# A change to a kernel

A Trainium2 kernel in Tile. Each change is traced through the code before it is run; then its result is given, and at the end why.

## The inputs

From the reference program:

~~~python
D_MODEL = 1024
BATCH = 1
SEQ = 512
DEPTH = 2
N_MIXERS = 2
N_CONV_LAYERS = (DEPTH + 1) // 2
N_MLA_LAYERS = DEPTH // 2
N_DENSE_LAYERS = (DEPTH + 1) // 2
N_MOE_LAYERS = DEPTH // 2
CONV_WIDTH = 3
N_HEADS = 8
QK_NOPE_DIM = 128
QK_ROPE_DIM = 64
QK_HEAD_DIM = QK_NOPE_DIM + QK_ROPE_DIM
V_HEAD_DIM = 128
Q_LORA_RANK = 384
KV_LORA_RANK = 256
ROPE_THETA = 10000.0
Q_BLOCK = 128
D_FF_DENSE = 2816
N_EXPERTS = 8
TOP_K = 2
D_FF_EXPERT = 2048
EPS = 1e-6
kernel_name = "hybrid_shortconv_mla_moe_trunk"
_drawn_inputs = setup_inputs
def setup_inputs(seed: int = 0) -> dict:
    key = jax.random.key(seed)
    ks = jax.random.split(key, 24)
    f32 = jnp.float32
    res_scale = (2 * DEPTH) ** -0.5
    def w(k, shape, fan_in, extra=1.0):
        return jax.random.normal(k, shape, f32) * (fan_in ** -0.5) * extra
    def gain(k, shape):
        return 1.0 + 0.02 * jax.random.normal(k, shape, f32)
    x = jax.random.normal(ks[0], (BATCH, SEQ, D_MODEL), f32)
    start = jax.random.randint(ks[1], (BATCH, 1), 0, 4096, dtype=jnp.int32)
    positions = (start + jnp.arange(SEQ, dtype=jnp.int32)[None, :]).astype(jnp.int32)
    return {
        "x": x,
        "positions": positions,
        "norm_mix": gain(ks[2], (DEPTH, D_MODEL)),
        "norm_ffn": gain(ks[3], (DEPTH, D_MODEL)),
        "conv_w_in": w(ks[4], (N_CONV_LAYERS, D_MODEL, 3 * D_MODEL), D_MODEL),
        "conv_w": w(ks[5], (N_CONV_LAYERS, CONV_WIDTH, D_MODEL), CONV_WIDTH),
        "conv_w_out": w(ks[6], (N_CONV_LAYERS, D_MODEL, D_MODEL), D_MODEL, res_scale),
        "mla_w_down": w(ks[7], (N_MLA_LAYERS, D_MODEL, Q_LORA_RANK + KV_LORA_RANK + QK_ROPE_DIM), D_MODEL),
        "mla_q_a_norm": gain(ks[8], (N_MLA_LAYERS, Q_LORA_RANK)),
        "mla_kv_a_norm": gain(ks[9], (N_MLA_LAYERS, KV_LORA_RANK)),
        "mla_w_uq": w(ks[10], (N_MLA_LAYERS, Q_LORA_RANK, N_HEADS * QK_HEAD_DIM), Q_LORA_RANK),
        "mla_w_ukv": w(ks[11], (N_MLA_LAYERS, KV_LORA_RANK, N_HEADS * (QK_NOPE_DIM + V_HEAD_DIM)), KV_LORA_RANK),
        "mla_q_norm": gain(ks[12], (N_MLA_LAYERS, QK_HEAD_DIM)),
        "mla_k_norm": gain(ks[13], (N_MLA_LAYERS, QK_HEAD_DIM)),
        "mla_w_o": w(ks[14], (N_MLA_LAYERS, N_HEADS * V_HEAD_DIM, D_MODEL), N_HEADS * V_HEAD_DIM, res_scale),
        "ffn_w_gate": w(ks[15], (N_DENSE_LAYERS, D_MODEL, D_FF_DENSE), D_MODEL),
        "ffn_w_up": w(ks[16], (N_DENSE_LAYERS, D_MODEL, D_FF_DENSE), D_MODEL),
        "ffn_w_down": w(ks[17], (N_DENSE_LAYERS, D_FF_DENSE, D_MODEL), D_FF_DENSE, res_scale),
        "moe_router": w(ks[18], (N_MOE_LAYERS, D_MODEL, N_EXPERTS), D_MODEL),
        "moe_w_gate": w(ks[19], (N_MOE_LAYERS, N_EXPERTS, D_MODEL, D_FF_EXPERT), D_MODEL),
        "moe_w_up": w(ks[20], (N_MOE_LAYERS, N_EXPERTS, D_MODEL, D_FF_EXPERT), D_MODEL),
        "moe_w_down": w(ks[21], (N_MOE_LAYERS, N_EXPERTS, D_FF_EXPERT, D_MODEL), D_FF_EXPERT, res_scale),
    }
def setup_inputs(seed=0):
    import zlib
    import numpy as np
    out = dict(_drawn_inputs(seed))
    spreads = {}
    factors = {'norm_ffn': 2.747,
     'mla_q_a_norm': 8.0,
     'mla_kv_a_norm': 7.525,
     'mla_q_norm': 8.0,
     'mla_k_norm': 8.0}
    for name, (base, spread) in spreads.items():
        noise = np.random.default_rng([zlib.crc32(name.encode()), seed]).standard_normal(out[name].shape)
        drawn = base * np.exp(spread * noise) if base else spread * noise
        out[name] = __import__('jax').numpy.asarray(drawn.astype(out[name].dtype))
    for name, factor in factors.items():
        out[name] = (out[name] * factor).astype(out[name].dtype)
    return out
~~~

## The kernel

This version passes the check below. Parts that the changes do not touch are left out, as marked.

~~~python
import math
from contextlib import ExitStack
from itertools import chain
import concourse.bass as bass
import concourse.tile as tile
from concourse import mybir
from concourse.bass import ds
from concourse._compat import with_exitstack
F32 = mybir.dt.float32
F32R = mybir.dt.float32r
BF16 = mybir.dt.bfloat16
I32 = mybir.dt.int32
AF = mybir.ActivationFunctionType
ALU = mybir.AluOpType
AX = mybir.AxisListType
PSUM = bass.MemoryType.PSUM
DRAM = bass.MemoryType.DRAM
P = 128
T = 512
D = 1024
NB = D // P
TB = T // P
EPS = 1e-6
H = 8
NE = 8
CAP = 152
HC = CAP // 2
ROWS = 640
NF = 16
CW = 2176
NFS = 4
TW = 16
V_MIX0, V_FFN0, V_MIX1, V_FFN1 = 0, 8, 16, 24
V_CONV = 32
V_QA = 56
V_KVA = 59
V_QN = 61
V_KN = 62
NV = 63
class Stream:
    def __init__(self, nc, raw_pool, pool, chunks, ahead, raws):
        self.nc, self.raw_pool, self.pool, self.chunks = nc, raw_pool, pool, chunks
        self.ahead, self.raws = ahead, raws
        self.limit = self.raw_limit = len(chunks)
        self.n_raw = self.n_split = self.n_lo = 0
        self.raw, self.hi, self.lo = {}, {}, {}
        self.k, self.j, self.manual = -1, TW, False
        self.raw_0 = self.raws2 = 0
    def load(self, parts=None):
        src, w, _ = self.chunks[self.n_raw]
        wt = CW if self.chunks[self.n_raw][2] is F32R else w
        slot = (self.n_raw - self.raw_0) % (self.raws + self.raws2)
        pool, n = (self.raw_pool, self.raws) if slot < self.raws else (self.raw_pool2, self.raws2)
        t = pool.tile([P, wt], F32, name="w_raw", tag="w_raw", bufs=n)
        self.raw[self.n_raw] = t
        self.n_raw += 1
        if parts is None:
            self.nc.sync.dma_start(t[:, :w], src)
            return
        a = 0
        for n in parts:
            self.nc.sync.dma_start(t[:, a:a + n], src[:, a:a + n])
            a += n
            yield
    def split_hi(self):
        k = self.n_split
        _, w, lo_dt = self.chunks[k]
        wt = CW if lo_dt is F32R else w
        hi = self.pool.tile([P, wt], F32R, name="w_hi", tag="w_hi", bufs=self.ahead + 1)
        self.nc.scalar.copy(hi[:, :w], self.raw[k][:, :w])
        self.hi[k] = hi
        self.n_split += 1
    def split_lo(self):
        k = self.n_lo
        _, w, lo_dt = self.chunks[k]
        wt = CW if lo_dt is F32R else w
        lo = self.pool.tile([P, wt], lo_dt, name="w_lo", tag="w_lo", bufs=self.ahead + 1)
        self.nc.vector.tensor_tensor(lo[:, :w], self.raw.pop(k)[:, :w], self.hi[k][:, :w].bitcast(F32), ALU.subtract)
        self.lo[k] = lo
        self.n_lo += 1
    def split(self, parts=None):
        if parts is None:
            self.split_hi()
            self.split_lo()
            return
        k = self.n_split
        raw = self.raw.pop(k)
        hi = self.hi[k] = self.pool.tile([P, CW], F32R, name="w_hi", tag="w_hi", bufs=self.ahead + 1)
        lo = self.lo[k] = self.pool.tile([P, CW], F32R, name="w_lo", tag="w_lo", bufs=self.ahead + 1)
        self.n_split += 1
        self.n_lo += 1
        a = 0
        for n in parts:
            s = slice(a, a + n)
            self.nc.scalar.copy(hi[:, s], raw[:, s])
            self.nc.vector.tensor_tensor(lo[:, s], raw[:, s], hi[:, s].bitcast(F32), ALU.subtract)
            a += n
            yield
    def chunk(self):
        self.k += 1
        if self.manual:
            return self.hi[self.k], self.lo[self.k]
        while self.n_split < min(self.k + self.ahead + 1, self.limit):
            while self.n_raw < min(self.n_split + self.raws, self.raw_limit):
                list(self.load())
            list(self.split())
        self.hi.pop(self.k - 1, None)
        self.lo.pop(self.k - 1, None)
        return self.hi[self.k], self.lo[self.k]
    def block(self):
        if self.j == TW:
            self.chunk()
            self.j = 0
        s = slice(self.j * P, (self.j + 1) * P)
        self.j += 1
        return self.hi[self.k][:, s], self.lo[self.k][:, s]
class Blocks:
    def __init__(self, tiles):
        self.tiles = tiles
    def __getitem__(self, idx):
        return self.tiles[idx[1] // 4][idx[0], idx[1] % 4, idx[2]]
@with_exitstack
def hybrid_trunk_kernel(ctx, tc, xT_in, pos_in, vecs_in, rope_g, invf_in, ident_in, cst_in, info_in, dslot_in, gain_in,
                        tab_init, w_a, w_hp, w_o, router_in, w_moe, out):
    nc = tc.nc
    mm = nc.tensor.matmul
    act = nc.scalar.activation
    tt = nc.vector.tensor_tensor
    ts = nc.vector.tensor_scalar
    stt = nc.vector.scalar_tensor_tensor
    cpool = ctx.enter_context(tc.tile_pool(name="cpool", bufs=1))
    spool = ctx.enter_context(tc.tile_pool(name="spool", bufs=2))
    dram = ctx.enter_context(tc.tile_pool(name="dram", bufs=1, space=DRAM))
    NA = 52
    chunks = [(w_a[i], 2048, F32R) for i in range(NA)]
    for n in ("h0", "h1", "h2", "o0", "h3", "o1", "o2", "o3"):
        i = int(n[1])
        chunks.append((w_hp[i], 2176, F32R) if n[0] == "h" else (w_o[i], 2048, F32R))
    assert len(chunks) == NA + 8
    n_dense = len(chunks)
    chunks += [(w_moe[i], 2048, BF16) for i in range(NE * 24)]
    xctx, wctx = ExitStack(), ExitStack()
    def right(c, name):
        return c.enter_context(tc.tile_pool(name=name, bufs=1, side="right"))
    xT = right(ctx, "xtpool").tile([P, NB, T], F32, name="xT")
    xpool = right(xctx, "xpool")
    ws = Stream(nc, right(wctx, "rpool"), right(wctx, "wpool"), chunks, 1, 2)
    ws.limit = n_dense
    ws.raw_limit = n_dense
    vec = cpool.tile([P, NV], F32, name="vec")
    parts = [384] * 5 + [128], [256, 384, 384, 1024]
    first = chain(ws.load(parts[0]), ws.load(parts[1]))
    for kb in range(NB):
        next(first)
        if kb == 0:
            nc.sync.dma_start(vec, vecs_in)
        if kb == 5:
            next(first)
        nc.sync.dma_start(xT[:, kb, :], xT_in[:, kb, :])
    list(first)
    ident = cpool.tile([P, P], F32, name="ident")
    ones = cpool.tile([P, P], F32, name="ones")
    nc.vector.memset(ones, 1.0)
    mhalf = cpool.tile([P, 16], F32, name="mhalf")
    nc.vector.memset(mhalf, -0.5)
    ones_b = cpool.tile([P, P], BF16, name="ones_b")
    nc.vector.memset(ones_b, 1.0)
    ident_b = cpool.tile([P, P], BF16, name="ident_b")
    tri = cpool.tile([P, P], BF16, name="tri")
    mask_b = cpool.tile([P, P], BF16, name="mask_b")
    info = cpool.tile([P, TB, 3 + 3 * NE], BF16, name="info")
    rest = cpool.tile([P, 76 + CAP], F32, name="rest")
    dslot = cpool.tile([HC, 2], F32, name="dslot")
    rhl = cpool.tile([P, NB, 2 * NE], F32R, name="rhl")
    def constants(pool):
        nc.sync.dma_start(ident, ident_in)
        tri_f = pool.tile([P, P], F32, name="trif", bufs=1)
        nc.gpsimd.dma_start(tri_f, cst_in[:, 0:P])
        mask_f = pool.tile([P, P], F32, name="maskf", bufs=1)
        nc.gpsimd.dma_start(mask_f, cst_in[:, P:2 * P])
        rt = pool.tile([P, NB, NE], F32, name="rt", bufs=1)
        nc.gpsimd.dma_start(rt, router_in)
        inf = pool.tile([P, TB, 3], F32, name="inf", bufs=1)
        nc.gpsimd.dma_start(inf, info_in)
        nc.gpsimd.dma_start(rest, cst_in[:, 2 * P:])
        nc.gpsimd.dma_start(dslot, dslot_in)
        nc.vector.tensor_copy(tri, tri_f)
        nc.vector.tensor_copy(mask_b, mask_f)
        nc.vector.tensor_copy(ident_b, ident)
        nc.vector.tensor_copy(info[:, :, 0:3], inf)
        tt(rt, rt, vec[:, V_FFN1:V_FFN1 + NB][:, :, None].to_broadcast([P, NB, NE]), ALU.mult)
        nc.scalar.copy(rhl[:, :, 0:NE], rt)
        tt(rhl[:, :, NE:], rt, rhl[:, :, 0:NE].bitcast(F32), ALU.subtract)
        zero = pool.tile([P, T], F32, name="zero", tag="t1")
        nc.vector.memset(zero, 0.0)
        for i in range(2):
            nc.gpsimd.dma_start(out[T:T + P, i * T:(i + 1) * T], zero)
            nc.gpsimd.dma_start(out[T + P:T + CAP, i * T:(i + 1) * T], zero[0:CAP - P])
    def rsqrt_s(out_t, m):
        n = 1
        for d in m.shape[1:]:
            n *= d
        h = mhalf[:, 0:n]
        if len(m.shape) == 3:
            h = h.rearrange("p (a b) -> p a b", a=m.shape[1])
        nc.gpsimd.tensor_tensor(out_t, m, h, ALU.pow)
    def col(i):
        return vec[:, i:i + 1]
    def block3(ps, kc, n, xh, xl):
        wh, wl = ws.block()
        mm(ps, wh, xh[:, kc, :], start=kc == 0, stop=False)
        mm(ps, wh, xl[:, kc, :], start=False, stop=False)
        mm(ps, wl, xh[:, kc, :], start=False, stop=kc == n - 1)
    def row3(ps, n, xh, xl):
        for kc in range(n):
            block3(ps, kc, n, xh, xl)
    def rsqrt(out_t, m, tmp):
        nc.scalar.sqrt(out_t, m)
        nc.vector.reciprocal(out_t, out_t)
        tt(tmp, out_t, out_t, ALU.mult)
        tt(tmp, tmp, m, ALU.mult)
        ts(tmp, tmp, -0.5, 1.5, op0=ALU.mult, op1=ALU.add)
        tt(out_t, out_t, tmp, ALU.mult)
    def quarter(part, i, dt=F32R):
        return xpool.tile([P, 4, T], dt, name=f"x{part}{i}", tag=f"x{part}{i}")
    def arena(part):
        return Blocks([quarter(part, i) for i in range(2)])
    def new_xs():
        return arena("h"), arena("l"), xpool.tile([P, T], F32, name="acc")
    def sumsq(acc, kb, src, pool):
        if kb == 0:
            act(acc, src, AF.Square)
        else:
            sq = pool.tile([P, T], F32, name="sq", tag="sq")
            act(sq, src, AF.Square)
            tt(acc, acc, sq, ALU.add)
    def split_x(xs, kb, g, pool):
        xh, xl, acc = xs
        act(xh[:, kb, :], xT[:, kb, :], AF.Copy, scale=col(g + kb))
        stt(xl[:, kb, :], xT[:, kb, :], col(g + kb), xh[:, kb, :].bitcast(F32), op0=ALU.mult, op1=ALU.subtract)
        sumsq(acc, kb, xT[:, kb, :], pool)
    def tok_sums(ps, acc):
        for tb in range(TB):
            mm(ps[:, tb:tb + 1], acc[:, tb * P:(tb + 1) * P], ones[:, 0:1], start=True, stop=True)
    rctx = ExitStack()
    rope_pool = rctx.enter_context(tc.tile_pool(name="rope", bufs=1))
    with tc.tile_pool(name="dn", bufs=1) as dn, tc.tile_pool(name="dt", bufs=2) as dt, \
            tc.tile_pool(name="dps", bufs=8, space=PSUM) as dps:
        def psum():
            return dps.tile([P, T], F32, name="ps", tag="ps")
        def norm_bcast(acc):
            ps = psum()
            mm(ps, ones, acc, start=True, stop=True)
            m = dt.tile([P, T], F32, name="t1")
            ts(m, ps, 1.0 / D, EPS, op0=ALU.mult, op1=ALU.add)
            r = dt.tile([P, T], F32, name="rb")
            rsqrt(r, m, dt.tile([P, T], F32, name="t2"))
            return r
        warm = dt.tile([P, T], BF16, name="warm", bufs=1)
        nc.vector.memset(warm, 0.0)
        ps = psum()
        for i in range(10):
            mm(ps, warm[:, 0:P], warm, start=i == 0, stop=i == 9)
        xs = new_xs()
        rows0 = [psum() for _ in range(3)]
        first = chain(ws.split(parts[0]), ws.split(parts[1]))
        for kb in range(NB):
            next(first)
            if kb == 5:
                next(first)
            split_x(xs, kb, V_MIX0, dt)
            for ps in rows0:
                block3(ps, kb, NB, xs[0], xs[1])
        list(first)
        assert ws.k == 1 and ws.j == 8
        gh = dn.tile([P, 11, T], F32R, name="ah")
        gl = dn.tile([P, 11, T], F32R, name="al")
        vpad = [dn.tile([P, T + 2], F32, name=f"vp{i}") for i in range(2)]
        for t in vpad:
            nc.vector.memset(t[:, 0:2], 0.0)
        for i in range(NB):
            pc, pu, pb = rows0 if i == 0 else [psum() for _ in range(3)]
            if i:
                row3(pc, NB, xs[0], xs[1])
                row3(pu, NB, xs[0], xs[1])
                row3(pb, NB, xs[0], xs[1])
            if i == 0:
                r = norm_bcast(xs[2])
                r2 = dn.tile([P, T], F32, name="r2")
                tt(r2, r, r, ALU.mult)
            c = dt.tile([P, T], F32, name="t1")
            tt(c, pc, r2, ALU.mult)
            vp = vpad[i % 2]
            tt(vp[:, 2:], pu, c, ALU.mult)
            y = dt.tile([P, T], F32, name="t2")
            act(y, vp[:, 0:T], AF.Copy, scale=col(V_CONV + i))
            stt(y, vp[:, 1:T + 1], col(V_CONV + 8 + i), y, op0=ALU.mult, op1=ALU.add)
            stt(y, vp[:, 2:T + 2], col(V_CONV + 16 + i), y, op0=ALU.mult, op1=ALU.add)
            b = dt.tile([P, T], F32, name="t1")
            tt(b, pb, r, ALU.mult)
            tt(y, y, b, ALU.mult)
            nc.scalar.copy(gh[:, i, :], y)
            tt(gl[:, i, :], y, gh[:, i, :].bitcast(F32), ALU.subtract)
            if i == 1:
                tables = rope_tables(tc, rope_pool, dt, pos_in, invf_in, rope_g)
                constants(dt)
        xs = new_xs()
        for fo in range(NB):
            ps = psum()
            row3(ps, NB, gh, gl)
            tt(xT[:, fo, :], ps, xT[:, fo, :], ALU.add)
            split_x(xs, fo, V_FFN0, dt)
        for half in range(2):
            ah = dn.tile([P, 11, T], F32R, name="ah")
            al = dn.tile([P, 11, T], F32R, name="al")
            for f in range(11):
                pg, pu = psum(), psum()
                row3(pg, NB, xs[0], xs[1])
                row3(pu, NB, xs[0], xs[1])
                if half == 0 and f == 0:
                    r = norm_bcast(xs[2])
                g = dt.tile([P, T], F32, name="t1")
                tt(g, pg, r, ALU.mult)
                act(g, g, AF.Silu)
                u = dt.tile([P, T], F32, name="t2")
# ... lines 326 to 331 left out
            for fo in range(NB):
# ... lines 333 to 335 left out
                if half == 1:
                    split_x(xs, fo, V_MIX1, dt)
    mctx = ExitStack()
    mp = mctx.enter_context(tc.tile_pool(name="mp", bufs=1))
    mps = mctx.enter_context(tc.tile_pool(name="mps", bufs=1, space=PSUM))
    def psum(tag="fs"):
        return mps.tile([P, T], F32, name=tag, tag=tag, bufs=NFS if tag == "fs" else 8 - NFS)
    def small(shape, name, bufs=2):
        return spool.tile([P] + shape, F32, name=name, tag=f"s_{name}", bufs=bufs)
    m1ctx = ExitStack()
    mt = m1ctx.enter_context(tc.tile_pool(name="m1", bufs=2))
    ch = mp.tile([P, 5, T], F32R, name="ch")
    cl = mp.tile([P, 5, T], F32R, name="cl")
    acc_q = mt.tile([P, T], F32, name="acc_q", bufs=1)
    acc_kv = mt.tile([P, T], F32, name="acc_kv", bufs=1)
    m = cpool.tile([P, 12], F32, name="m12")
    rs = cpool.tile([P, 12], F32, name="rs12")
    r1sq = cpool.tile([P, 4], F32, name="r1sq")
    r1, s_cq, s_ckv = rs[:, 0:4], rs[:, 4:8], rs[:, 8:12]
    def down_row(i):
        ps = psum("ps")
        row3(ps, NB, xs[0], xs[1])
        g = V_QA + i
        act(ch[:, i, :], ps, AF.Copy, scale=col(g))
        sumsq(acc_q if i < 3 else acc_kv, i if i < 3 else i - 3, ps, mt)
        stt(cl[:, i, :], ps, col(g), ch[:, i, :].bitcast(F32), op0=ALU.mult, op1=ALU.subtract)
# ... lines 362 to 377 left out
    kr_raw = mt.tile([P, T], F32, name="kr_raw")
# ... lines 379 to 381 left out
    kr_t = mt.tile([P, TB, 64], F32, name="kr_t")
# ... lines 383 to 388 left out
    ssr = cpool.tile([P, 4], F32, name="ssr")
    junk = mt.tile([P, 192], F32, name="junk", bufs=1)
# ... lines 391 to 393 left out
    def rope(dst, src, tb4, nh, which):
        t = [tables[:, which, i, :, None, :].to_broadcast([P, TB, nh, 32]) for i in range(4)]
        a = mt.tile([P, TB, nh, 32], F32, name="ra", tag="ra", bufs=1)
        b = mt.tile([P, TB, nh, 32], F32, name="rb2", tag="rb2", bufs=1)
# ... lines 398 to 401 left out
        a = mt.tile([P, TB, nh, 32], F32, name="ra", tag="ra", bufs=1)
        b = mt.tile([P, TB, nh, 32], F32, name="rb2", tag="rb2", bufs=1)
# ... lines 404 to 406 left out
    kr = mp.tile([P, TB, 1, 64], F32, name="kr")
    rope(kr, kr_t[:, :, None, :], TB, 1, 1)
    def bc(ap, shape):
        return ap[:, :, None].to_broadcast(shape)
    def split_ps(hi, lo, ps, g=None):
        if g is None:
            nc.scalar.copy(hi, ps)
            tt(lo, ps, hi.bitcast(F32), ALU.subtract)
        else:
            act(hi, ps, AF.Copy, scale=g)
            stt(lo, ps, g, hi.bitcast(F32), op0=ALU.mult, op1=ALU.subtract)
# ... lines 418 to 420 left out
    sc2 = cpool.tile([P, 8], F32, name="sc2")
    tt(sc2, rs[:, 4:12], rs[:, 4:12], ALU.mult)
    m1ctx.close()
    mt = mctx.enter_context(tc.tile_pool(name="mt", bufs=2))
    o_ar = [quarter(part, 0) for part in "hl"]
    qk_ar = [quarter(part, 1) for part in "hl"]
    b8 = [P, TB, 2]
    class Pair:
        def __init__(s, hp):
            s.hp = hp
            s.n_h, s.n_o = (0, 1, 2, 4)[hp], (3, 5, 6, 7)[hp]
            s.o = [t[:, 2 * (hp % 2):2 * (hp % 2) + 2, :] for t in o_ar]
            s.qr = [t[:, hp % 2, :] for t in qk_ar]
            s.kr = [t[:, 2 + hp % 2, :] for t in qk_ar]
            s.qT, s.kT, s.pt = {}, {}, {}
        def begin(s):
            s.w = ws.hi[NA + s.n_h], ws.lo[NA + s.n_h]
            s.q_sb = mp.tile([P, TB, 2, 192], F32, name="q_sb")
            s.k_sb = mp.tile([P, TB, 2, P], F32, name="k_sb")
            s.v = [mt.tile([P, TB, 2, P], F32R, name=n) for n in ("vh", "vl")]
            s.ssq, s.ssk = small([TB, 2], "ssq"), small([TB, 2], "ssk")
        def proj_kv(s, tb, tag):
# ... lines 443 to 445 left out
            for kc in range(2):
                w_s = slice(1152 + kc * 512, 1152 + (kc + 1) * 512)
                mm(ps, ch[:, 3 + kc, t_s], wh[:, w_s], start=kc == 0, stop=False)
                mm(ps, ch[:, 3 + kc, t_s], wl[:, w_s], start=False, stop=False)
                mm(ps, cl[:, 3 + kc, t_s], wh[:, w_s], start=False, stop=kc == 1)
            pv = ps.rearrange("p (h k d) -> p h k d", h=2, k=2)
            nc.scalar.copy(s.k_sb[:, tb], pv[:, :, 0, :])
            for h in range(2):
                junk = mt.tile([P, 192], F32, name="junk", bufs=1)
                act(junk[:, 0:P], pv[:, h, 0, :], AF.Square, accum_out=s.ssk[:, tb, h:h + 1])
            split_ps(s.v[0][:, tb], s.v[1][:, tb], pv[:, :, 1, :], s_ckv[:, tb:tb + 1])
        def proj_q(s, tb, tag):
# ... lines 458 to 460 left out
            for kc in range(3):
                w_s = slice(kc * 384, (kc + 1) * 384)
                mm(ps[:, 0:384], ch[:, kc, t_s], wh[:, w_s], start=kc == 0, stop=False)
                mm(ps[:, 0:384], ch[:, kc, t_s], wl[:, w_s], start=False, stop=False)
                mm(ps[:, 0:384], cl[:, kc, t_s], wh[:, w_s], start=False, stop=kc == 2)
            nc.scalar.copy(s.q_sb[:, tb], ps[:, 0:384].rearrange("p (h d) -> p h d", h=2))
            for h in range(2):
                junk = mt.tile([P, 192], F32, name="junk", bufs=1)
                act(junk, ps[:, h * 192:(h + 1) * 192], AF.Square, accum_out=s.ssq[:, tb, h:h + 1])
        def k_scales(s):
# ... lines 471 to 478 left out
            s.krh = mp.tile([P, TB, 2, 64], F32, name="krh")
            for h in range(2):
                nc.gpsimd.tensor_tensor(s.krh[:, :, h, :], kr[:, :, 0, :],
                                        s_k[:, :, h:h + 1].to_broadcast([P, TB, 64]), ALU.mult)
            for h in range(2):
                nc.gpsimd.tensor_tensor(s.k_sb[:, :, h, :], s.k_sb[:, :, h, :],
                                        a_k[:, :, h:h + 1].to_broadcast([P, TB, P]), ALU.mult)
        def q_scales(s):
            s_q = small([TB, 2], "s_q")
            ssq = s.ssq
            s.qro = mp.tile([P, TB, 2, 64], F32, name="qro")
            rope(s.qro, s.q_sb[:, :, :, 128:192], TB, 2, 0)
            tt(ssq, ssq, bc(sc2[:, 0:4], b8), ALU.mult)
            ts(ssq, ssq, 1.0 / 192, EPS, op0=ALU.mult, op1=ALU.add)
            rsqrt_s(s_q, ssq)
            tt(s_q, s_q, bc(s_cq, b8), ALU.mult)
            ts(s_q, s_q, 192.0 ** -0.5, None, op0=ALU.mult)
            s.s_q = s_q
        def prepare(s, tag="fs"):
# ... lines 498 to 505 left out
            for h in range(2):
                s.qT[h] = [mt.tile([P, T], F32R, name=n) for n in ("qTh", "qTl")]
                s.kT[h] = [mt.tile([P, T], F32R, name=n) for n in ("kTh", "kTl")]
# ... lines 509 to 512 left out
        def transposed(s, dst, src, g):
            ps = psum()
            for tb in range(TB):
                nc.tensor.transpose(ps[:, tb * P:(tb + 1) * P], src(tb), ident)
            split_ps(dst[0], dst[1], ps, g)
        def scores(s, h, qb):
            if qb == 0:
                s.pt = [mp.tile([P, TB, T], F32R, name=n) for n in ("pth", "ptl")]
# ... lines 521 to 525 left out
            for a, b in ((0, 0), (0, 1), (1, 0)):
                mm(ps[:, 0:n], s.qT[h][a][:, q_s], s.kT[h][b][:, 0:n], start=i == 0, stop=False)
                i += 1
            for a, b in ((0, 0), (0, 1), (1, 0)):
                mm(ps[:, 0:n], s.qr[a][rp, q_s], s.kr[b][rp, 0:n], start=False, stop=False)
            mm(ps[:, q_s], ident_b, mask_b, start=False, stop=True)
            mx = small([1], "mx", 4)
            nc.vector.tensor_reduce(mx, ps[:, 0:n], axis=AX.X, op=ALU.max)
            sq_ap = s.s_q[:, qb, h:h + 1]
            ts(mx, mx, sq_ap, -1.0, op0=ALU.mult, op1=ALU.mult)
            p = mt.tile([P, T], F32, name="p", bufs=3)
# ... lines 537 to 542 left out
        def probs(s, h, qb, p):
            n = (qb + 1) * P
            q_s = slice(qb * P, n)
            pt = psum("ps")
            for kb in range(qb + 1):
                nc.tensor.transpose(pt[:, kb * P:(kb + 1) * P], p[:, kb * P:(kb + 1) * P], ident)
            split_ps(s.pt[0][:, 0:qb + 1, q_s], s.pt[1][:, 0:qb + 1, q_s],
                     pt[:, 0:n].rearrange("p (k q) -> p k q", q=P))
        def values(s, h):
            ps = psum("ps")
            vh, vl = s.v
            for kb in range(TB):
                k_s = slice(kb * P, T)
                mm(ps[:, k_s], vh[:, kb, h, :], s.pt[0][:, kb, k_s], start=kb == 0, stop=False)
                mm(ps[:, k_s], vh[:, kb, h, :], s.pt[1][:, kb, k_s], start=False, stop=False)
                mm(ps[:, k_s], vl[:, kb, h, :], s.pt[0][:, kb, k_s], start=False, stop=kb == TB - 1)
            split_ps(s.o[0][:, h, :], s.o[1][:, h, :], ps)
        def head_mm(s, ps, fo, h, first=True, last=True):
            b_s = slice((2 * fo + h) * P, (2 * fo + h + 1) * P)
            mm(ps, s.wo[0][:, b_s], s.o[0][:, h, :], start=first, stop=False)
            mm(ps, s.wo[0][:, b_s], s.o[1][:, h, :], start=False, stop=False)
            mm(ps, s.wo[1][:, b_s], s.o[0][:, h, :], start=False, stop=last)
        def out_rows(s, heads):
            s.wo = ws.hi[NA + s.n_o], ws.lo[NA + s.n_o]
            for fo in range(NB):
                ps = psum()
                for h in heads:
                    s.head_mm(ps, fo, h, h == heads[0], h == heads[-1])
                tt(xT[:, fo, :], ps, xT[:, fo, :], ALU.add)
        def attend(s, h):
            p = {}
            for qb in range(TB + 1):
                if qb < TB:
                    p[qb] = s.scores(h, qb)
                if qb:
                    s.probs(h, qb - 1, p[qb - 1])
            s.values(h)
    def next_chunk():
        if ws.n_raw < ws.raw_limit:
            list(ws.load())
        list(ws.split())
# ... lines 584 to 597 left out
    acc = xpool.tile([P, T], F32, name="acc")
    mctx.close()
    rctx.close()
    mraw = ctx.enter_context(tc.tile_pool(name="mraw", bufs=1, reuse_waits="tile"))
    wmoe = ctx.enter_context(tc.tile_pool(name="wmoe", bufs=1, reuse_waits="tile"))
    fp = ctx.enter_context(tc.tile_pool(name="fp", bufs=2, reuse_waits="tile"))
    octx, pctx = ExitStack(), ExitStack()
    ot = octx.enter_context(tc.tile_pool(name="ot", bufs=2, reuse_waits="tile"))
    ips = ctx.enter_context(tc.tile_pool(name="ips", bufs=1, space=PSUM, reuse_waits="tile"))
    lps = pctx.enter_context(tc.tile_pool(name="lps", bufs=1, space=PSUM, reuse_waits="tile"))
    ops = pctx.enter_context(tc.tile_pool(name="ops", bufs=5, space=PSUM, reuse_waits="tile"))
    plt = lps.tile([P, T], F32, name="plt")
    misc = lps.tile([P, T], F32, name="misc")
# ... lines 611 to 613 left out
    ws.k, ws.raw_pool, ws.raws, ws.raw_limit = n_dense - 1, mraw, 5, len(chunks)
    ws.raw_0, ws.raws2 = n_dense, 1
    for _ in range(5):
        list(ws.load())
    man = ExitStack()
    man.enter_context(tc.manual_schedule())
    split = {}
    def logits(fo):
        xh, xl = split.pop(fo)
        mm(plt[0:2 * NE, :], rhl[:, fo, :], xh, start=fo == 0, stop=False)
        mm(plt[0:NE, :], rhl[:, fo, 0:NE], xl, start=False, stop=fo == NB - 1)
    for fo in range(NB):
        ps = ops.tile([P, T], F32, name="ps", tag="ps")
# ... lines 627 to 630 left out
        xh = ot.tile([P, T], F32R, name="xhr", bufs=3)
        xl = ot.tile([P, T], F32R, name="xlr", bufs=3)
# ... lines 633 to 637 left out
        sq = acc if fo == 0 else ot.tile([P, T], F32, name="sq", tag="sq")
        act(sq, xT[:, fo, :], AF.Square)
        if 0 < fo < NB - 1:
            nc.gpsimd.tensor_tensor(acc, acc, sq, ALU.add)
    tt(xl, xT[:, NB - 1, :], xh.bitcast(F32), ALU.subtract)
    tr = [[None, quarter(part, 1)] for part in "hl"]
    hps = []
    def rows_mm(i):
        hf, tb = divmod(i, TB)
        ps = ops.tile([P, T], F32, name="ps", tag="ps")
        hps.append(ps)
        for j in range(4):
            nc.tensor.transpose(ps[:, j * P:(j + 1) * P], xT[:, hf * 4 + j, tb * P:(tb + 1) * P], ident)
    def rows_ev(i):
        hf, tb = divmod(i, TB)
        hi, lo = tr[0][hf][:, tb, :], tr[1][hf][:, tb, :]
        act(hi, hps[i], AF.Copy, scale=r3[:, tb:tb + 1])
        stt(lo, hps[i], r3[:, tb:tb + 1], hi.bitcast(F32), op0=ALU.mult, op1=ALU.subtract)
# ... lines 656 to 660 left out
    lgt = ot.tile([2 * NE, T], F32, name="lgt", bufs=1)
# ... lines 662 to 666 left out
    for tb in range(TB):
        t_s = slice(tb * P, (tb + 1) * P)
        mm(pss[:, tb:tb + 1], acc[:, t_s], ones[:, 0:1], start=tb == 0, stop=tb == TB - 1)
    octx.close()
    wctx.close()
    gctx = ExitStack()
    gpool = right(gctx, "gpool")
    gain = gpool.tile([P, D], F32, name="gain")
    nc.gpsimd.dma_start(gain, gain_in)
    class Expert:
        def __init__(s, block_row, slot):
            s.block_row, s.slot = block_row, slot
        def select(s, e, eng):
            s.oh = fp.tile([P, TB, CAP], BF16, name="oh", bufs=1)
            for tb in range(TB):
                eng.tensor_scalar(s.oh[:, tb, :], iota, pos[:, tb, e:e + 1], None, op0=ALU.is_equal)
        def find(s, e):
            ps = ips.tile([P, 2, 2, 4], F32, name="ip")
            for k, c in enumerate((0, 3 + 3 * e)):
                for hf in range(2):
                    for tb in range(TB):
                        mm(ps[0:HC, k, hf, 0:3], s.oh[:, tb, hf * HC:(hf + 1) * HC], info[:, tb, c:c + 3],
                           start=tb == 0 and hf == 0 and k == 0, stop=tb == TB - 1 and hf == 1 and k == 1)
            s.place(ps[0:HC])
        def place(s, pv):
            idf = fp.tile([HC, 2, 2], F32, name="idf", bufs=2)
            s.ids = fp.tile([HC, 2, 2], I32, name="ids", bufs=2)
            nc.vector.tensor_reduce(idf[:, :, 0], pv[:, 0, :, 0:2], axis=AX.X, op=ALU.add)
            tt(idf[:, :, 1], pv[:, 0, :, 2], dslot, ALU.mult)
            tt(idf[:, :, 1], idf[:, :, 0], idf[:, :, 1], ALU.subtract)
            tt(idf[:, :, 1], idf[:, :, 1], dslot, ALU.add)
            nc.vector.tensor_copy(s.ids, idf)
            s.src = lambda hf: s.ids[:, hf, 0:1]
            s.dst = lambda hf: s.ids[:, hf, 1:2]
            s.gate = fp.tile([HC, 2], F32, name="gate", bufs=3)
            nc.vector.tensor_reduce(s.gate, pv[:, 1, :, 0:3], axis=AX.X, op=ALU.add)
            s.gate_ap = lambda hf: s.gate[:, hf:hf + 1]
        def gather(s):
            s.xr = late[0].tile([HC, 2, D], F32, name="xr")
            for hf in range(2):
                nc.gpsimd.indirect_dma_start(
                    out=s.xr[:, hf, :], out_offset=None, in_=hrow,
                    in_offset=bass.IndirectOffsetOnAxis(ap=s.src(hf), axis=0))
        def hold(s):
            s.xe, s.xb = xe2[:, :, s.slot], xb2[:, :, s.slot]
        def load_mm(s, g):
            if g == 0:
                s.hold()
            f0, f1 = ((0, 3), (3, 6), (6, 8))[g]
            ps = tps.tile([P, T], F32, name="tp", tag="tp")
            s.pv = ps[:, 0:(f1 - f0) * CAP].rearrange("p (f s) -> p f s", s=CAP)
            for f in range(f0, f1):
                for hf in range(2):
                    nc.tensor.transpose(s.pv[:, f - f0, hf * HC:(hf + 1) * HC],
                                        s.xr[:, hf, f * P:(f + 1) * P], ident[0:HC, 0:HC])
        def load_ev(s, g):
            f0, f1 = ((0, 3), (3, 6), (6, 8))[g]
            nc.scalar.copy(s.xe[:, f0:f1, 0, :], s.pv)
            nc.scalar.copy(s.xb[:, f0:f1, :], s.pv)
            tt(s.xe[:, f0:f1, 1, :], s.pv, s.xe[:, f0:f1, 0, :].bitcast(F32), ALU.subtract)
        def row(s, ps, hl, n, x2, xb, flip, late=()):
            order = [k for k in range(n) if k not in late]
            for kcs in (order, list(late)):
                for part in ((1, 0) if flip else (0, 1)):
                    for i, p in enumerate(ps):
                        for kc in kcs:
                            first = kc == order[0] and part == (1 if flip else 0)
                            final = kc == (late or order)[-1] and part == (0 if flip else 1)
                            if part == 0:
                                mm(p[:, 0:2 * CAP], hl[i][kc][0], x2[:, kc, :, :], start=first, stop=final)
                            else:
                                mm(p[:, 0:CAP], hl[i][kc][1], xb[:, kc, :], start=first, stop=final)
        def hidden_mm(s, f, flip):
            if f == 0:
                s.ae = ep2.tile([P, NF, 2, CAP], F32R, name="ae", bufs=1)
                s.ab = ep2.tile([P, NF, CAP], BF16, name="ab", bufs=1)
            s.ps = gps.tile([P, 2, T], F32, name="gu", tag="gu")
            b = s.block_row(2 * NB)
            s.row([s.ps[:, 0], s.ps[:, 1]], [b[0:NB], b[NB:]], NB, s.xe, s.xb, flip)
        def hidden_add(s):
            s.p2 = ep2.tile([P, 2, CAP], F32, name="p2")
            nc.scalar.copy(s.p2, s.ps[:, :, CAP:2 * CAP])
            tt(s.p2, s.ps[:, :, 0:CAP], s.p2, ALU.add)
        def hidden_gate(s):
            s.sg = ep2.tile([P, CAP], F32, name="sg")
            act(s.sg, s.p2[:, 0], AF.Silu)
            tt(s.sg, s.sg, s.p2[:, 1], ALU.mult)
        def hidden_split(s, f):
            nc.scalar.copy(s.ae[:, f, 0, :], s.sg)
            tt(s.ae[:, f, 1, :], s.sg, s.ae[:, f, 0, :].bitcast(F32), ALU.subtract)
            nc.scalar.copy(s.ab[:, f, :], s.sg)
        def down_mm(s, fo, flip):
            if fo == 0:
                s.y = late[0].tile([P, NB, CAP], F32, name="y")
            if fo % 2 == 0:
                s.ps = gps.tile([P, 2, T], F32, name="gu", tag="gu")
            s.row([s.ps[:, fo % 2]], [s.block_row(NF)], NF, s.ae, s.ab, flip, (NF - 1,) if fo == 0 else ())
        def down_add(s, fo):
            p2 = ep2.tile([P, 2, CAP], F32, name="p2")
            nc.scalar.copy(p2, s.ps[:, :, CAP:2 * CAP])
            tt(s.y[:, fo - 1:fo + 1, :], s.ps[:, :, 0:CAP], p2, ALU.add)
        def store_mm(s, g):
            if g == 0:
                s.yt = late[0].tile([HC, 2, D], F32, name="yt", bufs=1)
            hf, q = divmod(g, 2)
            s.tp = tps.tile([P, T], F32, name="tp", tag="tp")
            for i in range(4):
                nc.tensor.transpose(s.tp[0:HC, i * P:(i + 1) * P], s.y[:, q * 4 + i, hf * HC:(hf + 1) * HC], ident)
        def store_ev(s, g):
            hf, q = divmod(g, 2)
            act(s.yt[:, hf, q * T:(q + 1) * T], s.tp[0:HC, :], AF.Copy, scale=s.gate_ap(hf))
            if q == 1:
                nc.gpsimd.indirect_dma_start(
                    out=out, out_offset=bass.IndirectOffsetOnAxis(ap=s.dst(hf), axis=0),
                    in_=s.yt[:, hf, :], in_offset=None, compute_op=ALU.add)
    late = []
    def static_row(n):
        return [ws.block() for _ in range(n)]
    ws.raw_pool2 = ctx.enter_context(tc.tile_pool(name="mraw2", bufs=1, reuse_waits="tile"))
    list(ws.load())
    ep = ctx.enter_context(tc.tile_pool(name="ep", bufs=2, reuse_waits="tile"))
    octx = ExitStack()
    ot = octx.enter_context(tc.tile_pool(name="ot2", bufs=1, reuse_waits="tile"))
    hrow = dram.tile([T, D], F32, name="hrow")
    ebase, lower, tokf = rest[:, 0:8], rest[:, 8:72], rest[:, 72:76]
    iota = rest[:, 76:76 + CAP]
    sh3 = [P, TB, NE]
    sh4 = [P, TB, NE, NE]
    def ot1(shape, name, dt=F32):
        return ot.tile(shape, dt, name=name, tag=name)
    for part in range(2):
        tr[part][0] = quarter("hl"[part], 0)
    ws.pool = wmoe
    ws.ahead, ws.limit, ws.manual = 2, len(chunks), True
    ws.split_hi()
    ws.split_hi()
    sel = ot1([P, TB + 1, NE], "sel", BF16)
    nc.gpsimd.memset(sel[:, TB, :], 0.0)
    sel_b = sel[:, 0:TB, :]
    m4 = small([TB], "m4")
# ... lines 807 to 820 left out
    rank = cpool.tile(sh3, F32, name="rank")
    nc.vector.tensor_reduce(rank, cmp, axis=AX.X, op=ALU.add)
    ts(sel_b, rank, 2.0, None, op0=ALU.is_lt)
    mm(pc, tri, sel, start=True, stop=False)
    for tb in range(TB):
        mm(pc[:, tb + 1:, :], ones_b, sel[:, tb:tb + 1, :].to_broadcast([P, TB - tb, NE]), start=False, stop=tb == TB - 1)
    mx = ot1([P, TB], "mx4")
    nc.vector.tensor_reduce(mx, lg, axis=AX.X, op=ALU.max)
    pos = cpool.tile(sh3, F32, name="pos")
    stt(pos, pc[:, 0:TB, :], 1.0, sel_b, op0=ALU.add, op1=ALU.mult)
    cnt = cpool.tile([P, NE], F32, name="cnt")
# ... lines 832 to 834 left out
    for tb in range(TB):
        for e, eng in enumerate((nc.vector, nc.gpsimd)):
            eng.tensor_scalar(oh2[:, tb, e], iota, pos[:, tb, e:e + 1], None, op0=ALU.is_equal)
    ex[0].select(0, nc.gpsimd)
    xe2 = ep.tile([P, NB, 2, 2, CAP], F32R, name="xe", bufs=1)
    xb2 = ep.tile([P, NB, 2, CAP], BF16, name="xb", bufs=1)
# ... lines 841 to 846 left out
    for f in range(NB):
        ps = ops.tile([P, T], F32, name="ps", tag="ps")
        pv = ps[:, 0:2 * CAP].rearrange("p (e s) -> p e s", e=2)
        for part in range(2):
            for tb in range(TB):
                mm(pv, tr[part][f // 4][:, tb, (f % 4) * P:(f % 4 + 1) * P], oh2[:, tb],
                   start=part == 0 and tb == 0, stop=part == 1 and tb == TB - 1)
        g = col(V_FFN1 + f)
        act(xe2[:, f, :, 0, :], pv, AF.Copy, scale=g)
# ... lines 856 to 864 left out
    gts = cpool.tile(sh3, F32, name="gts")
# ... lines 866 to 875 left out
    tt(gv[:, :, :, 2], gl, gv[:, :, :, 1], ALU.subtract)
    octx.close()
    pctx.close()
    ep2 = ctx.enter_context(tc.tile_pool(name="ep2", bufs=2, reuse_waits="tile"))
    gps = ctx.enter_context(tc.tile_pool(name="gps", bufs=2, space=PSUM, reuse_waits="tile"))
    tps = ctx.enter_context(tc.tile_pool(name="tps", bufs=3, space=PSUM, reuse_waits="tile"))
    base = {}
    def base_mm(g):
        tb, hf = divmod(g, 2)
        base[g] = tps.tile([P, T], F32, name="tp", tag="tp")
        for i in range(4):
            nc.tensor.transpose(base[g][:, i * P:(i + 1) * P], xT[:, hf * 4 + i, tb * P:(tb + 1) * P], ident)
    def base_ev(g):
        tb, hf = divmod(g, 2)
        hs = ep2.tile([P, T], F32, name="hs", bufs=2)
        nc.scalar.copy(hs, base[g])
        nc.sync.dma_start(out[tb * P:(tb + 1) * P, hf * T:(hf + 1) * T], hs)
    def hrow_piece(tb):
        hs = gpool.tile([P, D], F32, name="hs")
        for hf in range(2):
            h = hs[:, hf * T:(hf + 1) * T]
            hi, lo = [t[hf][:, tb, :].bitcast(F32) for t in tr]
            nc.gpsimd.tensor_tensor(h, hi, lo, ALU.add)
            nc.gpsimd.tensor_tensor(h, h, gain[:, hf * T:(hf + 1) * T], ALU.mult)
        nc.gpsimd.dma_start(hrow[tb * P:(tb + 1) * P, :], hs)
    last_k = len(chunks) - 1
    for e in range(NE):
        x, nxt, prv = ex[e], ex[e + 1] if e + 1 < NE else None, ex[e - 1] if e else None
        for c in range(24):
            k = 24 * e + c
            storing = prv and 1 <= c <= 4
            loading = nxt and e > 0 and c in (17, 19, 21)
            based = e == 0 and c >= NF
            if storing:
                prv.store_mm(c - 1)
# ... lines 911 to 940 left out
            if e == 0:
                if c == 2:
                    x.find(0)
                    nxt.select(1, nc.gpsimd)
                if c in (2, 4, 6, 8):
                    hrow_piece(c // 2 - 1)
                if c == 9:
                    nxt.find(1)
                if c == 12:
                    gctx.close()
                    xctx.close()
                    late.append(right(ctx, "late"))
            elif nxt and c == 3:
                nxt.select(e + 1, nc.gpsimd)
            elif nxt and c == 6:
                nxt.find(e + 1)
                nxt.gather()
    extra = cpool.tile([P, NE + 1], I32, name="extra")
    nx = ep2.tile([P, NE + 1], F32, name="nx", bufs=1)
    nx2 = ep2.tile([P, NE], F32, name="nx2", bufs=1)
# ... lines 961 to 968 left out
    nc.scalar.copy(extra, nx)
    man.close()
    tab = dram.tile([NE * ROWS, 16], I32, name="tab")
    any_extra = nc.values_load(extra[0:1, NE:NE + 1], min_val=0, max_val=3)
    with tc.For_i(0, any_extra, 3):
        nc.gpsimd.dma_start(tab, tab_init)
        pay = ep.tile([P, TB, 16], I32, name="pay", bufs=1)
        nc.vector.memset(pay, 0)
# ... lines 977 to 979 left out
        slot = ep.tile(sh3, F32, name="slot", bufs=1)
        tt(slot, pos, ebase[:, None, :].to_broadcast(sh3), ALU.add)
        idxf = ep.tile([P, TB, 2], F32, name="idxf", bufs=1)
        for k in range(2):
            w = ep.tile(sh3, F32, name="selk", bufs=1)
            stt(w, rank, float(k), slot, op0=ALU.is_equal, op1=ALU.mult)
            nc.vector.tensor_reduce(idxf[:, :, k], w, axis=AX.X, op=ALU.add)
        idx = ep.tile([P, TB, 2], I32, name="idx", bufs=1)
        nc.vector.tensor_copy(idx, idxf)
        for tb in range(TB):
            for k in range(2):
                nc.gpsimd.indirect_dma_start(
                    out=tab, out_offset=bass.IndirectOffsetOnAxis(ap=idx[:, tb, k:k + 1], axis=0),
                    in_=pay[:, tb, :], in_offset=None)
        with tc.For_i(0, NE, 1) as e:
            n_chunk = nc.values_load(extra[0:1, ds(e, 1)], min_val=0, max_val=3)
            with tc.For_i(0, n_chunk, 1) as i:
                tx = ep.tile([HC, 2, 16], I32, name="tx", bufs=1)
                gx = ep.tile([HC, 2], I32, name="gx", bufs=1)
                for hf in range(2):
                    r0 = ds(e * ROWS + i * CAP + (CAP + hf * HC), HC)
                    nc.sync.dma_start(tx[:, hf, :], tab[r0])
                    nc.sync.dma_start(gx[:, hf:hf + 1], tab[r0, ds(e + 2, 1)])
                wx = Stream(nc, mraw, wmoe, [(w_moe[ds(e * 24 + c, 1)].rearrange("o p w -> (o p) w"), 2048, BF16)
                                             for c in range(24)], 2, 5)
                x = Expert(lambda n: [wx.block() for _ in range(n)], 0)
                x.src, x.dst = (lambda hf: tx[:, hf, 0:1]), (lambda hf: tx[:, hf, 1:2])
                x.gate_ap = lambda hf: gx[:, hf:hf + 1].bitcast(F32)
                x.gather()
                for g in range(3):
                    x.load_mm(g)
                    x.load_ev(g)
                for f in range(NF):
                    x.hidden_mm(f, 0)
                    x.hidden_add()
                    x.hidden_gate()
                    x.hidden_split(f)
                for fo in range(NB):
                    x.down_mm(fo, 0)
                    if fo % 2:
                        x.down_add(fo)
                for g in range(4):
                    x.store_mm(g)
                    x.store_ev(g)
def rope_tables(tc, cpool, mt, pos_in, invf_in, rope_g):
    nc = tc.nc
    act = nc.scalar.activation
    tt = nc.vector.tensor_tensor
    ts = nc.vector.tensor_scalar
    stt = nc.vector.scalar_tensor_tensor
    rg = cpool.tile([P, 128], F32, name="rg")
    nc.gpsimd.dma_start(rg, rope_g)
    posi = cpool.tile([P, TB], I32, name="posi")
    nc.gpsimd.dma_start(posi, pos_in)
    invf = cpool.tile([P, 32], F32, name="invf")
    nc.gpsimd.dma_start(invf, invf_in)
    posf = cpool.tile([P, TB], F32, name="posf")
    nc.vector.tensor_copy(posf, posi)
    sh = [P, TB, 32]
    ang = mt.tile(sh, F32, name="ang")
    k = mt.tile(sh, F32, name="angk")
    tt(ang, posf[:, :, None].to_broadcast(sh), invf[:, None, :].to_broadcast(sh), ALU.mult)
    magic = 1.5 * 2.0 ** 23
    ts(k, ang, 1.0 / (2.0 * math.pi), magic, op0=ALU.mult, op1=ALU.add)
    ts(k, k, -magic, None, op0=ALU.add)
    rest = 2.0 * math.pi
    for i in range(6):
        q = 2.0 ** (-3 - 6 * i)
        piece = math.floor(rest / q) * q if i < 5 else rest
        rest -= piece
        stt(ang, k, -piece, ang, op0=ALU.mult, op1=ALU.add)
    lim = 3.1415925
    ts(ang, ang, lim, -lim, op0=ALU.min, op1=ALU.max)
    sin = mt.tile(sh, F32, name="sin")
    cos = mt.tile(sh, F32, name="cos")
    act(sin, ang, AF.Sin)
    act(cos, ang, AF.Sin, scale=0.5)
    tt(cos, cos, cos, ALU.mult)
    ts(cos, cos, -2.0, 1.0, op0=ALU.mult, op1=ALU.add)
    tab = cpool.tile([P, 2, 4, TB, 32], F32, name="ropetab")
    for w in range(2):
        g1 = rg[:, w * 64:w * 64 + 32][:, None, :].to_broadcast(sh)
        g2 = rg[:, w * 64 + 32:w * 64 + 64][:, None, :].to_broadcast(sh)
        tt(tab[:, w, 0], cos, g1, ALU.mult)
        tt(tab[:, w, 1], sin, g2, ALU.mult)
        tt(tab[:, w, 2], cos, g2, ALU.mult)
        tt(tab[:, w, 3], sin, g1, ALU.mult)
    return tab
def _host(inp):
    import numpy as np
    a = {k: np.asarray(v) for k, v in inp.items()}
    f = np.float32
    def fm(v):
        return np.ascontiguousarray(v.reshape(-1, P).T)
    def blocks(w):
        k, n = w.shape
        return w.reshape(k // P, P, n // P, P).transpose(2, 0, 1, 3)
    def pack(b):
        b = b.reshape(-1, TW, P, P)
        return b.transpose(0, 2, 1, 3).reshape(-1, P, TW * P)
    x = a["x"][0]
    xT = np.ascontiguousarray(x.T.reshape(NB, P, T).transpose(1, 0, 2))
    pos = np.ascontiguousarray(a["positions"].reshape(TB, P).T)
    qn, kn = a["mla_q_norm"][0], a["mla_k_norm"][0]
    vecs = np.concatenate([fm(a["norm_mix"][0]), fm(a["norm_ffn"][0]), fm(a["norm_mix"][1]), fm(a["norm_ffn"][1]),
                           fm(a["conv_w"][0][0]), fm(a["conv_w"][0][1]), fm(a["conv_w"][0][2]),
                           fm(a["mla_q_a_norm"][0]), fm(a["mla_kv_a_norm"][0]), fm(qn[:128]), fm(kn[:128])], 1)
    assert vecs.shape == (P, NV)
    rope_g = np.ascontiguousarray(np.broadcast_to(np.concatenate([qn[128:], kn[128:]])[None], (P, 128)))
    invf = np.ascontiguousarray(np.broadcast_to(
        (10000.0 ** (-np.arange(0, 64, 2) / 64.0)).astype(f)[None], (P, 32)))
    ident = np.eye(P, dtype=f)
# ... lines 1092 to 1126 left out
    gain = np.ascontiguousarray(np.broadcast_to(a["norm_ffn"][1][None], (P, D)))
    dslot = np.ascontiguousarray((T + np.arange(CAP)).astype(f).reshape(2, HC).T)
    cst = np.ascontiguousarray(np.concatenate([tri, causal, ebase, lower, tok, iota], 1))
    tab = np.zeros((NE * ROWS, 16), np.int32)
    tab[:, 1] = T + np.arange(NE * ROWS) % CAP
    return dict(xT_in=xT, pos_in=pos, vecs_in=vecs, rope_g=rope_g, invf_in=invf, ident_in=ident, cst_in=cst, info_in=info, dslot_in=dslot, gain_in=gain,
                tab_init=tab, w_a=w_a, w_hp=w_hp, w_o=w_o, router_in=router, w_moe=w_moe)
def kernel(**inputs):
    import concourse.bacc as _bacc
    import concourse.tile as _tile
    import numpy as _np
    from concourse.bass_utils import run_bass_kernel_spmd as _run
    nc = _bacc.Bacc("TRN2", target_bir_lowering=False, num_devices=1)
    arrays, args = {}, {}
    for name, a in _host(inputs).items():
        a = _np.ascontiguousarray(a)
        arrays[name] = a
        args[name] = nc.dram_tensor(name, a.shape, mybir.dt.from_np(a.dtype), kind="ExternalInput").ap()
    args["out"] = nc.dram_tensor("out", (T + CAP, D), F32, kind="ExternalOutput").ap()
# ... lines 1146 to 1150 left out
~~~

## The check

Each version is built for the chip and then run in the instruction-level simulator with its race detector on. The run must end, and the outputs must be finite and agree with the reference within bounds. A version can fail by a data race, a semaphore race, a deadlock, NaN or inf, wrong values, a read of memory that it has not written, or a refusal by the build. The simulator fills memory that was never written with NaN and refuses most reads of bytes that still belong to an earlier tile. Tile gives a tile its slot at its first write; tiles of one tag take their slots in the order in which the code first writes them, while other ready work may be reordered; a deadlock over slots is found when the kernel is built.

## Change 1, to the kernel above

~~~diff
--- before.py
+++ after.py
@@ -175,15 +175,15 @@
     def constants(pool):
         nc.sync.dma_start(ident, ident_in)
         tri_f = pool.tile([P, P], F32, name="trif", bufs=1)
-        nc.gpsimd.dma_start(tri_f, cst_in[:, 0:P])
+        nc.sync.dma_start(tri_f, cst_in[:, 0:P])
         mask_f = pool.tile([P, P], F32, name="maskf", bufs=1)
-        nc.gpsimd.dma_start(mask_f, cst_in[:, P:2 * P])
+        nc.sync.dma_start(mask_f, cst_in[:, P:2 * P])
         rt = pool.tile([P, NB, NE], F32, name="rt", bufs=1)
-        nc.gpsimd.dma_start(rt, router_in)
+        nc.sync.dma_start(rt, router_in)
         inf = pool.tile([P, TB, 3], F32, name="inf", bufs=1)
-        nc.gpsimd.dma_start(inf, info_in)
-        nc.gpsimd.dma_start(rest, cst_in[:, 2 * P:])
-        nc.gpsimd.dma_start(dslot, dslot_in)
+        nc.sync.dma_start(inf, info_in)
+        nc.sync.dma_start(rest, cst_in[:, 2 * P:])
+        nc.sync.dma_start(dslot, dslot_in)
         nc.vector.tensor_copy(tri, tri_f)
         nc.vector.tensor_copy(mask_b, mask_f)
         nc.vector.tensor_copy(ident_b, ident)
@@ -194,8 +194,8 @@
         zero = pool.tile([P, T], F32, name="zero", tag="t1")
         nc.vector.memset(zero, 0.0)
         for i in range(2):
-            nc.gpsimd.dma_start(out[T:T + P, i * T:(i + 1) * T], zero)
-            nc.gpsimd.dma_start(out[T + P:T + CAP, i * T:(i + 1) * T], zero[0:CAP - P])
+            nc.sync.dma_start(out[T:T + P, i * T:(i + 1) * T], zero)
+            nc.sync.dma_start(out[T + P:T + CAP, i * T:(i + 1) * T], zero[0:CAP - P])
     def rsqrt_s(out_t, m):
         n = 1
         for d in m.shape[1:]:
@@ -256,6 +256,8 @@
             r = dt.tile([P, T], F32, name="rb")
             rsqrt(r, m, dt.tile([P, T], F32, name="t2"))
             return r
+        man = ExitStack()
+        man.enter_context(tc.manual_schedule())
         warm = dt.tile([P, T], BF16, name="warm", bufs=1)
         nc.vector.memset(warm, 0.0)
         ps = psum()
@@ -264,6 +266,7 @@
         xs = new_xs()
         rows0 = [psum() for _ in range(3)]
         first = chain(ws.split(parts[0]), ws.split(parts[1]))
+        ws.manual = True
         for kb in range(NB):
             next(first)
             if kb == 5:
@@ -272,7 +275,8 @@
             for ps in rows0:
                 block3(ps, kb, NB, xs[0], xs[1])
         list(first)
-        assert ws.k == 1 and ws.j == 8
+        ws.manual = False
+        man.close()
         gh = dn.tile([P, 11, T], F32R, name="ah")
         gl = dn.tile([P, 11, T], F32R, name="al")
         vpad = [dn.tile([P, T + 2], F32, name=f"vp{i}") for i in range(2)]
@@ -1028,11 +1032,11 @@
     ts = nc.vector.tensor_scalar
     stt = nc.vector.scalar_tensor_tensor
     rg = cpool.tile([P, 128], F32, name="rg")
-    nc.gpsimd.dma_start(rg, rope_g)
+    nc.sync.dma_start(rg, rope_g)
     posi = cpool.tile([P, TB], I32, name="posi")
-    nc.gpsimd.dma_start(posi, pos_in)
+    nc.sync.dma_start(posi, pos_in)
     invf = cpool.tile([P, 32], F32, name="invf")
-    nc.gpsimd.dma_start(invf, invf_in)
+    nc.sync.dma_start(invf, invf_in)
     posf = cpool.tile([P, TB], F32, name="posf")
     nc.vector.tensor_copy(posf, posi)
     sh = [P, TB, 32]
~~~

### Trace

1. The hunks, in order.
 - `constants`: six input loads (`tri_f`, `mask_f`, `rt`, `inf`, `rest`, `dslot`) go from the GpSimd queue to the SP queue.
 - `constants`, tail: the four stores of `zero` into `out[T:T + CAP]` go to SP as well. `zero` has tag `t1`.
 - `dn` block: `man` opens a manual schedule before `warm`.
 - `ws.manual = True` is set before the `kb` loop. This touches `w_raw`, `w_hi`, `w_lo`, `ws.k`, `ws.j` and `ws.n_split`.
 - After the loop, the assert is removed, `ws.manual = False` is set and `man` is closed.
 - `rope_tables`: `rg`, `posi` and `invf` load on SP.

2. Legality of the SP loads. The Trainium skill ("DMA: Bandwidth & Descriptors") ties casting and accumulating DMAs to GpSimd.
 - None of the moved DMAs accumulates.
 - `posi` is I32 and `positions` is int32. `invf` is cast with `.astype(f)`, `dslot` with `.astype(f)`, and `rope_g` is built from float32 gains.
 - `out` and `zero` are F32.
 - The arrays for `router_in`, `info_in` and parts of `cst_in` are built in left-out lines of `_host`; their dtypes cannot be read. The targets are F32, and nothing printed suggests another source type.
 - Descriptor counts are tiny: `rt` has 64 contiguous floats per partition, `posi` has 4 ints, and `zero[0:24]` has 24 rows. All are far below 65,535 per engine.

3. Ordering of the zero stores. Are they still ordered against `store_ev`, which accumulates into `out` from GpSimd?
 - Formerly both were on GpSimd, yet sharing that queue did not order the zero stores' writes before the later accumulate's read and write of the same rows, so a tracked dependency was needed already.
 - `base_ev` writes `out[0:T]` from `nc.sync`, and the same `indirect_dma_start(out=out, ...)` accumulates over it. That is an SP write followed by a GpSimd accumulate on the same DRAM tensor, the very form that the zero rows now take.
 - Tile generates the semaphores from the access history, and the scatter names all of `out`. The zero rows fall under the same edge.

4. The source `zero`. Its memset precedes the stores, and the next user of its `t1` slot must wait for their completion. Can SP sit blocked behind a weight load while DVE waits for that slot?
 - A load is traced only when `n_raw < n_split + raws`, with `raws` 2. The tile whose slot it takes has index n_raw−2, below `n_split`, so its split is traced earlier.
 - Every wait points to earlier code, whichever queue carries the DMA. No cycle forms in code order.

5. Stream state before the change, as a baseline.
 - At kb=0, `next(first)` makes `n_split` 1. The first `block()` sees j=16 and calls `chunk()`: k=0, the bound is 0+1+1=2, so chunk 2 is loaded and chunk 1 is split whole.
 - At kb=5 the second generator takes `k = self.n_split` = 2, so parts[1] is applied to chunk 2.

6. Stream state with `manual` on.
 - kb=0: the split writes hi[0] columns 0:384 and `n_split` is 1. `chunk()` only sets k=0 and returns `self.hi[0]`, which exists. Blocks 0, 1, 2 read columns 0:384, just written.
 - kb=3: four parts give columns 0:1536. Blocks 9..11 read 1152:1536.
 - kb=4: columns reach 1920. Blocks 12..14 end at 1920.
 - kb=5: the sixth part, 128, fills 1920:2048. The second `next(first)` ends the first generator and starts the second. There k = `n_split` = 1, `self.raw.pop(1)` finds the raw tile loaded with parts[1], and hi[1] columns 0:256 are written. Block 15 reads chunk 0. Then j=16 makes k=1, and blocks 0, 1 read 0:256.
 - kb=6: columns 256:640; blocks 2..4 read 256:640.
 - kb=7: columns 640:1024; blocks 5..7 read 640:1024.
 - `list(first)` writes 1024:2048, for a total of 256+384+384+1024 = 2048.
 Every block is written before it is read. At the end k=1 and j=8, so the removed assert would still hold.

7. Slots inside the manual section, where a blocked engine cannot be helped by reordering.
 - `w_hi` and `w_lo` have `bufs` 2: tiles 0 and 1 take both slots with no reuse. `w_raw` gets no new tile here.
 - PSUM: the warm tile plus three `rows0` is 4 of 8 banks.
 - `xh`, `xl` and `acc` are first uses.
 - `sq` has two slots and seven tiles, kb=1..7. The tile of kb=3 waits for the DVE add of kb=1, which comes earlier on DVE and needs only the ACT square of kb=1.
 Engine orders are ACT: copy, xh, square; DVE: lo, xl, add; PE: `block3`. Each wait is on code already passed. The input DMAs were all traced before the section.

8. Return to automatic mode. Does the stream recover with `n_split` 2 and `n_raw` 2?
 - i=0's work after the close uses no block. i=1 uses chunk 1, j=8..15, then calls `chunk()` with k=2.
 - The bound is 2+1+1=4. `n_raw` rises 2→4, loading chunks 2 and 3 over raw 0 and 1, both split. `split()` gives hi[2] over hi[0], whose last read was block 15.
 - `n_split`=3: chunk 4 is loaded over raw 2, already split. The next `split()` gives hi[3] over hi[1], and all sixteen of its blocks are already traced.
 - `pop(1)` follows. At k=3 the bound is 5 and one chunk is split per call: the steady state.

9. hi[0] and lo[0] are never popped from the dict. Can that hold the slot?
 - Release depends on a tile's accessors. The printed manual path of `chunk()` returns before its pops too, and the expert phase runs 192 chunks through three slots by that path. Any pops in its left-out lines are unseen.
 - `ws.hi[NA + s.n_h]` is also read without a pop in `begin`. A dictionary entry adds no access.

10. Nesting of the manual schedule. It opens and closes inside the `with` for `dn`, `dt`, `dps`. The name `man` is rebound later to a fresh `ExitStack`, after this one is closed. The later one also opens after automatic code and is followed by automatic code (the `For_i`), so both transitions already occur. Does PE need a value from after the close? No: `norm_bcast` reads `xs[2]` afterwards, and `rows0` is evacuated afterwards.

11. Rope loads. `posf` copies `posi` after its DMA, `ang` reads `invf`, and the table products read `rg`. Each is a tracked read after write on a tile in a `bufs=1` pool; the names and shapes are unchanged. Likewise `rhl` reads `rt` and `info` reads `inf`.

12. Weighing. Arithmetic, PSUM groups and tile sizes do not change. The riskiest new access is PE's read of hi[1] at kb=5 with the automatic split switched off; it is closed by `k = self.n_split` in `split(parts)`, which now equals 1, followed by the 256-column write. The remaining doubt is a hidden dtype in `_host` and a second manual section. The forecast is a pass.

Verdict before the run: it passes the check (chance of passing: 88 in 100).

### Result

The version passed the check.

## Why change 1 passed

A near version deadlocked:

~~~text
DeadlockException: Deadlock detected!
Tile w_hi_235 (needed by I-237, InstTensorCopy from kernel.py::95) is waiting for a slot of tag 'w_hi' (without tag= or offset=, a tile's tag is its name) of pool 'wpool' (bufs=2); all of that tag's slots are held by w_hi_147, w_hi_156.
Tile w_raw_349 (needed by I-350, InstDMACopy from kernel.py::58) is waiting for a slot of tag 'w_raw' (without tag= or offset=, a tile's tag is its name) of pool 'rpool' (bufs=2); all of that tag's slots are held by w_raw_154, w_raw_347.
If the tiles on a line above must be live at the same time, raise bufs= for their tag or give some of them another tag.
  line 1148, in kernel: with _tile.TileContext(nc) as tc:
~~~

From that version to this one:

~~~diff
--- before.py
+++ after.py
@@ -267,4 +267,5 @@
         rows0 = [psum() for _ in range(3)]
         first = chain(ws.split(parts[0]), ws.split(parts[1]))
+        ws.manual = True
         for kb in range(NB):
             next(first)
@@ -275,4 +276,5 @@
                 block3(ps, kb, NB, xs[0], xs[1])
         list(first)
+        ws.manual = False
         man.close()
         gh = dn.tile([P, 11, T], F32R, name="ah")
~~~

The place most likely to break is `kb == 5`, where the second generator from `ws.split(parts[1])` starts inside the manual schedule. `ws.manual = True` keeps it right. `chunk()` then only advances `k`, `n_split` is still 1, and the generator fills `hi[1]`. Only two `w_hi` tiles exist in the section, and `bufs=self.ahead + 1` gives two slots.

Without that line, the first `block()` calls an automatic `chunk()` at `kb == 0`. It loads chunk 2 and splits chunk 1 whole, taking the second slot. At `kb == 5` the generator reads `k = self.n_split` as 2 and its scalar copy needs a third `w_hi` slot. Chunk 0's tile is still owed block 15, traced later in the same pass. That matmul needs `xh[:, 5, :]`, written on ScalarE by `split_x` after the blocked copy. The manual order cannot put the later activation first, so the cycle closes.

This matches `w_hi_235` waiting on `w_hi_147` and `w_hi_156`, likely chunks 2, 0 and 1. The `w_raw_349` line is likely a follower: `w_raw_154`, likely chunk 2, cannot finish its split. The slot count and order come from the code; the held slots come from the message. In the kernel before change 1 the automatic schedule could move that ready activation ahead, and it passed.

On a chip. No chip run of this version is shown, and a pass in the simulator leaves that open.

The trace in hindsight. The forecast was right. Step 6 decided it: `n_split` is 1 when the second generator starts, and every block's columns are written first. Step 7 closed the slot risk with two `w_hi` tiles in two slots. Step 5 had the facts behind the near deadlock, but its effect under manual order was not followed.

Step 4 is false in "a load is traced only when `n_raw < n_split + raws`": `next_chunk` tests `ws.n_raw < ws.raw_limit`, and the opening loads and the five expert loads test neither.

The pass settles the dtype doubt of step 2 and the second manual section of step 10 for the build and simulator. Steps 2 and 9 touched left-out lines and said so.

To carry over. When a manual schedule is put around code that calls a helper which splits ahead, count the tiles of each tag taken inside it, and check that no copy needing a slot precedes, on its own engine, the work that the slot's last reader needs.
